# A change to a kernel

A Trainium2 kernel in Tile. Each change is traced through the code before it is run; then its result is given, and at the end why.

## The inputs

From the reference program:

~~~python
D_MODEL = 1024
BATCH = 1
SEQ = 256
DEPTH = 1
GRID_W = 64
N_MEM = 256
EPS = 1e-6
ATT_HEADS = 8
ATT_KV_HEADS = 2
ATT_HEAD_DIM = 64
ATT_WIDTH = ATT_HEADS * ATT_HEAD_DIM
KV_WIDTH = ATT_KV_HEADS * ATT_HEAD_DIM
ROPE_THETA = 10000.0
Q_BLOCK = 128
SGU_GROUPS = 4
SGU_WIDTH = 512
SGU_GROUP_CH = SGU_WIDTH // SGU_GROUPS
SGU_CHUNK = 128
IN_COLS = ATT_WIDTH + 2 * KV_WIDTH + 2 * SGU_WIDTH + 2 * D_MODEL
X_HEADS = 4
X_HEAD_DIM = 128
X_WIDTH = X_HEADS * X_HEAD_DIM
N_GROUPS = 4
EXPERTS_PER_GROUP = 4
N_EXPERTS = N_GROUPS * EXPERTS_PER_GROUP
TOP_K = 2
D_EXPERT = 512
DEPTH_2 = 2
N_MIXERS = 2
SB_HEADS = 16
SB_HEAD_DIM = D_MODEL // SB_HEADS
RET_HEADS = 8
RET_QK_DIM = D_MODEL // RET_HEADS
RET_V_DIM = 2 * RET_QK_DIM
RET_CHUNK = 128
ROPE_BASE = 10000.0
N_EXPERTS_2 = 16
EXPERTS_PER_GROUP_2 = N_EXPERTS_2 // N_GROUPS
D_EXPERT_2 = D_MODEL // 2
N_SB = (DEPTH_2 + 1) // 2
N_RET = DEPTH_2 // 2
DEEPNORM_ALPHA = (2 * DEPTH_2) ** 0.25
LN_EPS = 1e-5
def setup_inputs(seed=0):
    out = dict(first_inputs(seed))
    for name, value in second_inputs(seed + 1).items():
        if name != "x":
            out[name + "_2"] = value
    return out
def setup_inputs(seed=0):
    import zlib
    import numpy as np
    out = dict(_drawn_inputs(seed))
    spreads = {}
    factors = {'b_rg': 2.683, 'ret_gn_g_2': 8.0, 'router_b_2': 8.0}
    for name, (base, spread) in spreads.items():
        noise = np.random.default_rng([zlib.crc32(name.encode()), seed]).standard_normal(out[name].shape)
        drawn = base * np.exp(spread * noise) if base else spread * noise
        out[name] = __import__('jax').numpy.asarray(drawn.astype(out[name].dtype))
    for name, factor in factors.items():
        out[name] = (out[name] * factor).astype(out[name].dtype)
    return out
~~~

## The kernel

This version passes the check below. Parts that the changes do not touch are left out, as marked.

~~~python
from contextlib import ExitStack
import numpy as np
import concourse.bass as bass
from concourse import mybir
F32 = mybir.dt.float32
F32R = mybir.dt.float32r
I32 = mybir.dt.int32
AF = mybir.ActivationFunctionType
ALU = mybir.AluOpType
AX = mybir.AxisListType.X
PSUM = bass.MemoryType.PSUM
P = 128
D = 1024
EPS = 1e-6
# ... lines 15 to 44 stand in the diff
        t = self.k.b8(f"w{i}")
        self.k.nc.sync.dma_start(t[:], self.units[i][0])
        self.tiles.append(t)
    def fill(self, n, end=None):
        while len(self.tiles) - self.done < n and len(self.tiles) < (end or len(self.units)):
            self.load()
    def pop(self, ada):
        i = self.of[ada].pop(0)
        while len(self.tiles) <= i:
# ... lines 54 to 60 stand in the diff
        t = self.tiles[i]
        self.tiles[i] = None
        return t[:].rearrange("p (a b) -> p a b", a=4)
    def _split(self, i, h):
        k = self.k
        w = self.tiles[i][:, h * 1024 : (h + 1) * 1024]
        if h:
            self.tiles[i] = None
        hl = k.b8(f"hl{i}", F32R)
        wh, wl = hl[:, 0:1024], hl[:, 1024:2048]
        k.nc.scalar.copy(wh, w)
        k.nc.vector.tensor_sub(wl, w, wh.bitcast(F32))
        self.ready[i, h] = hl
    def split_ahead(self, n, h0=0):
        for j, i in enumerate(self.of[False][: n + 1]):
            if i >= len(self.tiles) or self.units[i][1] == "m":
                return
            for h in range(2):
                if n > 0:
                    if (i, h) not in self.ready:
                        self._split(i, h)
                    n -= 1
    def halves(self):
        i = self.pop(False)
        assert self.units[i][1] == "d", (i, self.units[i])
        for h in range(2):
            if (i, h) not in self.ready:
# ... lines 88 to 90 left out
            else:
                if (i, 1) not in self.ready:
                    self._split(i, 1)
                self.split_ahead(DEPTH - 1)
            yield self.ready.pop((i, h))
class Kernel:
    def __init__(self, ctx, tc, ap, dbg=None, stop=None):
        self.tc, self.nc, self.ap, self.dbg, self.stop = tc, tc.nc, ap, dbg, stop
# ... lines 99 to 105 stand in the diff
        self.auxp = mk("aux", 4, space=PSUM)
        self.n = 0
    def nm(self, s):
        self.n += 1
        return f"{s}_{self.n}"
    def b8(self, name, dt=F32, shape=(P, 2048)):
        return self.p8.tile(list(shape), dt, tag="b8", name=self.nm(name))
    def b4(self, name, dt=F32, shape=(P, 1024)):
        return self.p4.tile(list(shape), dt, tag="b4", name=self.nm(name))
    def b2(self, name, dt=F32, shape=(P, 512)):
        return self.p2.tile(list(shape), dt, tag="b2", name=self.nm(name))
    def sm(self, name, shape, dt=F32, tag=None, bufs=None):
        w = int(np.prod(shape[1:]))
        w = 1 << (w - 1).bit_length()
        if tag is None:
            tag, bufs = f"s{w}", bufs or (12 if w <= 32 else 3)
        return self.ps_.tile(list(shape), dt, tag=tag, name=self.nm(name), bufs=bufs or 2)
    def keep(self, name, shape, dt=F32):
        return self.pc.tile(list(shape), dt, tag=name, name=name)
    def mm(self, name="mm"):
        return self.mmp.tile([P, 512], F32, tag="mm", name=self.nm(name))
    def aux(self, name="ax"):
        return self.auxp.tile([P, 512], F32, tag="ax", name=self.nm(name))
    def dump(self, name, ap):
        if self.dbg is not None and name in self.dbg:
            self.nc.gpsimd.dma_start(self.dbg[name], ap)
    def cst(self, a, n=1):
        return self.C[:, a : a + n]
    def vec(self, a, n=1):
        return self.V[:, a : a + n]
    def tables(self, name):
        self.tc.keep_in_program_order(self.nc.scalar.preload_act_table_set(name))
# ... lines 138 to 150 left out
    def stats(self, x, name, st=None):
# ... lines 152 to 165 left out
    def rms(self, x, name, st=None):
        nc = self.nc
        mv = self.stats(x, name, st)
        ms = self.sm(name + "q", [P, 2])
# ... lines 170 to 172 left out
    def normed(self, x, name, st=None, out=None):
        nc = self.nc
        r = self.rms(x, name, st)
        xn = self.b8(name + "n") if out is None else out
        for t in range(2):
            nc.vector.tensor_scalar(xn[:, t * D : (t + 1) * D], x[:, t * D : (t + 1) * D], r[:, t : t + 1], None, ALU.mult)
        return xn
# ... lines 180 to 182 left out
    def trans(self, src, name, nk, scale=None, shift=None, parts=True, full=False):
        nc = self.nc
        H = L = Y = None
        if parts:
            H = self.b8(name + "H", F32R, (P, nk, 256)) if nk > 4 else self.b4(name + "H", F32R, (P, nk, 256))
            L = self.b8(name + "L", F32R, (P, nk, 256)) if nk > 4 else self.b4(name + "L", F32R, (P, nk, 256))
        if full:
            Y = self.b8(name + "Y", F32, (P, nk, 256))
# ... lines 191 to 217 left out
        for _ in gen:
# ... lines 219 to 222 left out
    def dense(self, H, L, nu, evac, k0=0, nk4=4, ncol=512, ps=None, begin=True, end=True):
# ... lines 224 to 227 left out
        for u in range(nu):
            for h, hl in enumerate(self.S.halves()):
# ... lines 230 to 232 left out
                first, last = begin and u == 0 and h == 0, end and u == nu - 1 and h == 1
# ... lines 234 to 244 left out
    def denseT(self, H, L, nu, evac):
        nc = self.nc
        ps = [self.mm("dt") for _ in range(4)]
        for u in range(nu):
            for h, hl in enumerate(self.S.halves()):
                wh = hl[:, :1024].rearrange("p (a b) -> p a b", a=2)
                wl = hl[:, 1024:].rearrange("p (a b) -> p a b", a=2)
                del hl
                first, last = u == 0 and h == 0, u == nu - 1 and h == 1
                for j in range(4):
                    o = ps[j][:, :256]
                    cs = slice(j * P, (j + 1) * P)
                    for c in range(2):
                        k = u * 4 + h * 2 + c
                        nc.tensor.matmul(o, wh[:, c, cs], H[:, k, :], start=(first and c == 0), stop=False)
                        nc.tensor.matmul(o, wh[:, c, cs], L[:, k, :], start=False, stop=False)
                        nc.tensor.matmul(o, wl[:, c, cs], H[:, k, :], start=False, stop=(last and c == 1))
                    if last:
                        evac(j, o)
                yield
    def setup(self):
        nc = self.nc
        self.C = self.keep("cst", [P, NCST])
        self.V = self.keep("vec", [P, NVEC])
        self.rows = self.keep("rows", [32, 512])
        self.x = self.b8("x")
        nc.sync.dma_start(self.x[:, :D], self.ap["x"][:P])
        nc.scalar.dma_start(self.x[:, D:], self.ap["x"][P:])
        nc.scalar.dma_start(self.V[:], self.ap["vec"])
# ... lines 274 to 279 stand in the diff
        m = self.sm(name + "m", [P, 2])
        nc.vector.tensor_reduce(m[:], s3, AX, ALU.max)
        nc.vector.tensor_scalar(m[:], m[:], -scale, None, ALU.mult)
        e = self.b2(name + "e")
        s = self.sm(name + "s", [P, 2])
        for i in range(2):
            nc.scalar.activation(e[:, i * 256 : (i + 1) * 256], ps[:, i * 256 : (i + 1) * 256], AF.Exp, bias=m[:, i : i + 1], scale=scale, accum_out=s[:, i : i + 1])
        r = self.sm(name + "r", [P, 2])
        nc.vector.reciprocal(r[:], s[:])
        for i in range(2):
            nc.vector.tensor_scalar(e[:, i * 256 : (i + 1) * 256], e[:, i * 256 : (i + 1) * 256], r[:, i : i + 1], None, ALU.mult)
        return e
    def probT(self, e, name):
        nc = self.nc
        ps = self.aux(name)
        for kt in range(2):
            for qt in range(2):
                nc.tensor.transpose(ps[:, (kt * 2 + qt) * P : (kt * 2 + qt + 1) * P], e[:, qt * 256 + kt * P : qt * 256 + (kt + 1) * P], self.ident)
        pt = self.b2(name + "T")
        nc.vector.tensor_copy(pt[:], ps[:])
        return pt
    def block1(self):
# ... lines 302 to 306 left out
        hH, hL, _ = self.T(lambda t, k: xn[:, t * D + k * P : t * D + (k + 1) * P], "h", 8, scale=lambda k: self.vec(V_GMIX + k))
# ... lines 308 to 342 left out
        for i, (h0, nh) in enumerate(((0, 8), (8, 2))):
            src = qk[:, :, h0 * 64 : (h0 + nh) * 64].rearrange("p t (h d) -> p t h d", d=64)
            dst = qr[:, :, h0 * 64 : (h0 + nh) * 64].rearrange("p t (h d) -> p t h d", d=64)
            for t in range(2):
                xe, xo = src[:, t, :, 0:32], src[:, t, :, 32:64]
# ... lines 348 to 359 left out
            def f(t, ps):
                nc.scalar.activation(uv[:, i, t, :], ps[:], AF.Gelu_apprx_tanh)
# ... lines 362 to 382 left out
            def f(t, ps):
                nc.scalar.activation(sig[i][:, t * D + n * 512 : t * D + (n + 1) * 512], ps[:], AF.Tanh, scale=0.5)
# ... lines 385 to 389 left out
        fill = gates()
# ... lines 391 to 422 left out
        sH, sL, _ = self.T(lambda t, k: yg[:, t * 512 + k * P : t * 512 + (k + 1) * P], "sg", 4)
        del vm, yg, uv
        def ev_y(i, n):
            def f(t, ps):
                o = sig[i][:, t * D + n * 512 : t * D + (n + 1) * 512]
                nc.vector.scalar_tensor_tensor(o, o, 1.0, ps[:], ALU.add, ALU.mult)
                if i == 1:
                    a = sig[0][:, t * D + n * 512 : t * D + (n + 1) * 512]
                    nc.gpsimd.tensor_add(a, a, o)
# ... lines 432 to 435 left out
        gH, gL, _ = self.T(lambda t, k: mn[:, t * D + k * P : t * D + (k + 1) * P], "g", 8, scale=lambda k: self.vec(V_GMEM + k))
# ... lines 437 to 439 left out
        mH, mL, _ = self.T(lambda t, k: m[:, t * D + k * P : t * D + (k + 1) * P], "m", 8, scale=0.5)
# ... lines 441 to 443 left out
            def f(t, ps):
                o = x[:, t * D + n * 512 : t * D + (n + 1) * 512]
                nc.vector.tensor_add(o, o, ps[:])
                self.part_stats(x, st, t, n)
            return f
        st = self.new_stats("xc")
# ... lines 450 to 461 left out
        cH, cL, _ = self.T(lambda t, k: xn[:, t * D + k * P : t * D + (k + 1) * P], "c", 8, scale=lambda k: self.vec(V_GCROSS + k))
# ... lines 463 to 476 left out
        fill = self.dense(gH, gL, 2, ev_cv)
# ... lines 478 to 484 left out
        for h in range(4):
            pt = pts.pop(0)
# ... lines 487 to 492 left out
        st = self.new_stats("xm")
# ... lines 494 to 501 left out
        st = self.sm("sgs", [P, 2, 6])
# ... lines 503 to 536 left out
        self.ada, self.ada_open = {}, []
# ... lines 538 to 553 left out
    def ada_post(self):
        nc = self.nc
        while self.ada_open:
            a, n, ps = self.ada_open.pop(0)
            tT = self.ada[a]
            part = self.b2("part")
            nc.scalar.copy(part[:], ps[:])
            del ps
            if n < 4:
                pt = self.aux("adt")
                for j in range(4):
                    nc.tensor.matmul(pt[:, j : j + 1], part[:, j * P : (j + 1) * P], self.cst(C_SELA), start=True, stop=True)
                b = self.vec(V_ADAB + a * 16 + n * 4, 4)
                o = tT[:, n * 4 : n * 4 + 4]
                if n < 2:
                    nc.vector.tensor_add(o, pt[:, :4], b)
                else:
                    nc.vector.scalar_tensor_tensor(o, pt[:, :4], 1.0, b, ALU.add, ALU.add)
                if n == 3:
                    if a:
                        q = self.sm("cmb", [P, 8])
                        nc.vector.tensor_mul(q[:], self.vec(V_LNB + 8 * (a - 1), 8), tT[:, 8:16])
                        nc.vector.tensor_add(tT[:, 0:8], tT[:, 0:8], q[:])
                    nc.vector.tensor_mul(tT[:, 8:16], tT[:, 8:16], self.vec(V_LNG + 8 * (a - 1) if a else V_GF, 8))
            else:
                pg = self.aux("adg")
                nc.tensor.matmul(pg[:32, :], self.sel(R_ADAG + 2 * a + n - 4), part[:], start=True, stop=True)
                nc.vector.tensor_add(self.rows[:], self.rows[:], pg[:32, :])
    def sel(self, r):
        return self.C[:, C_SELW + 31 - r : C_SELW + 63 - r]
    def row_tile(self, r, add=0.0):
# ... lines 585 to 596 left out
        for _ in range(n):
# ... lines 598 to 606 left out
    def first_max(self, L, n, key, name):
# ... lines 608 to 610 left out
        oh = self.sm(name + "o", [P, 2, n])
# ... lines 612 to 617 left out
    def route(self, lg, first):
# ... lines 619 to 624 left out
        else:
            el = lg[:, :, 0:16]
            m = self.sm("lm", [P, 2])
            nc.vector.tensor_reduce(m[:], el, AX, ALU.max)
# ... lines 629 to 632 left out
            nc.vector.tensor_reduce(s[:], pr[:], AX, ALU.add)
# ... lines 634 to 641 left out
            nc.vector.tensor_reduce(gs[:].rearrange("p t g -> p (t g)"), sums[:], AX, ALU.max)
            goh, _ = self.first_max(gs[:], 4, key4, "g")
        off = self.sm("of", [P, 2, 4])
        nc.vector.tensor_scalar(off[:], goh[:], BIG, -BIG, ALU.mult, ALU.add)
        ml = self.sm("ml", [P, 2, 16])
        for t in range(2):
            e3 = el[:, t].rearrange("p (g e) -> p g e", e=4)
            m3 = ml[:, t].rearrange("p (g e) -> p g e", e=4)
            nc.vector.tensor_mul(m3, e3, goh[:, t].unsqueeze(2).to_broadcast([P, 4, 4]))
            nc.vector.tensor_add(m3, m3, off[:, t].unsqueeze(2).to_broadcast([P, 4, 4]))
# ... lines 652 to 658 stand in the diff
        nc.vector.tensor_sub(w2[:], m2[:], m1[:])
        nc.scalar.activation(w2[:], w2[:], AF.Exp)
        w1 = self.sm("w1", [P, 2])
        nc.vector.tensor_scalar(w1[:], w2[:], 1.0, None, ALU.add)
        nc.vector.reciprocal(w1[:], w1[:])
        if first:
# ... lines 665 to 668 left out
            nc.vector.tensor_reduce(gv[:], ge[:], AX, ALU.add)
            nc.vector.reciprocal(gv[:], gv[:])
            nc.vector.tensor_mul(w1[:], w1[:], gv[:])
        nc.vector.tensor_mul(w2[:], w2[:], w1[:])
        cb = self.sm("cb", [P, 2, 16])
        tp = self.sm("ct", [P, 2, 16])
        nc.vector.tensor_mul(cb[:], o1[:], bc(w1, 16))
# ... lines 676 to 793 stand in the diff
                    pc = B["pc"]
                    nc.tensor.matmul(pc[:], PT[:, t * P : (t + 1) * P], yh[:], start=True, stop=False)
                    nc.tensor.matmul(pc[:], PT[:, t * P : (t + 1) * P], yl[:], start=False, stop=True)
                    a = x[:, t * D + n * 512 : t * D + (n + 1) * 512]
# ... lines 798 to 875 stand in the diff
        va = self.sm(name + "v", [P, 2])
        nc.vector.tensor_scalar(va[:], mv[:, :, 1], LN_EPS, None, ALU.add)
        rs = self.rsqrt(va[:], 2, name)
        for t in range(2):
            o = x[:, t * D : (t + 1) * D]
            nc.vector.tensor_scalar(o, o, mv[:, t, 0:1], rs[:, t : t + 1], ALU.subtract, ALU.mult)
    def last_norm(self, x, st, g, b):
# ... lines 883 to 885 left out
        nc.vector.tensor_scalar(va[:], mv[:, :, 1], LN_EPS, None, ALU.add)
        rs = self.rsqrt(va[:], 2, "nl")
        off = self.sm("nlo", [P, 1])
        nc.vector.scalar_tensor_tensor(off[:], mv[:, 1, 0:1], -1.0, rs[:, 1:2], ALU.mult, ALU.mult)
        for t, n in ((1, 1), (0, 0), (0, 1), (1, 0)):
            c = slice(n * 512, (n + 1) * 512)
            o = x[:, t * D + n * 512 : t * D + (n + 1) * 512]
            if (t, n) == (1, 1):
                nc.scalar.activation(o, o, AF.Identity, bias=off[:], scale=rs[:, 1:2])
                nc.gpsimd.tensor_mul(o, o, g[:, c])
                nc.gpsimd.tensor_add(o, o, b[:, c])
            else:
                nc.vector.scalar_tensor_tensor(o, o, mv[:, t, 0:1], g[:, c], ALU.subtract, ALU.mult)
                nc.vector.scalar_tensor_tensor(o, o, rs[:, t : t + 1], b[:, c], ALU.mult, ALU.add)
# ... lines 900 to 914 left out
    def stick(self, x, rows, gate):
        nc = self.nc
        tT = self.ada[0]
        hH, hL, _ = self.T(lambda t, k: x[:, t * D + k * P : t * D + (k + 1) * P], "b", 8, scale=lambda k: tT[:, 8 + k : 9 + k], shift=lambda k: tT[:, k : k + 1])
        self.ada_post()
        self.S.look = 7
# ... lines 921 to 924 left out
                def f(j, ps):
                    nc.scalar.activation(dst[:, i * 4 + j, :], ps, AF.Copy, scale=sc)
# ... lines 927 to 932 left out
        tri, ntri = self.cst(C_TRI, P), self.cst(C_NTRI, P)
# ... lines 934 to 989 left out
        fill = proj(1)
# ... lines 991 to 995 left out
        rows = None
        st = self.new_stats("n0")
        ps = [[self.mm("dn") for _ in range(2)] for _ in range(2)]
        def ev_r(n):
            def f(t, ps):
                self.residual(x, ps[:], gate, t, n)
                self.part_stats(x, st, t, n)
# ... lines 1003 to 1006 left out
        fill = half(0)
# ... lines 1008 to 1019 left out
        after = [self.row_tile(R_LNG), self.row_tile(R_LNB)]
        self.S.look = 11
# ... lines 1022 to 1057 left out
    def retain(self, x, rows):
        nc = self.nc
        tT = self.ada[2]
        hH, hL, _ = self.T(lambda t, k: x[:, t * D + k * P : t * D + (k + 1) * P], "e", 8, scale=lambda k: tT[:, 8 + k : 9 + k], shift=lambda k: tT[:, k : k + 1])
        self.ada_post()
        self.S.look = 5
# ... lines 1064 to 1070 left out
            def f(j, ps):
                held[j] = ps
                if j % 2:
                    a, b = held.pop(j - 1), ps
                    t1, t2 = self.b2("t1", F32, (P, 256)), self.b2("t2", F32, (P, 256))
                    oa, ob = dst[:, i * 4 + j - 1, :], dst[:, i * 4 + j, :]
                    nc.vector.tensor_mul(oa, a, cos[:])
                    nc.vector.tensor_mul(t1[:], b, sin[:])
                    nc.vector.tensor_mul(ob, b, cos[:])
                    nc.vector.tensor_mul(t2[:], a, sin[:])
                    nc.gpsimd.tensor_sub(oa, oa, t1[:])
                    nc.gpsimd.tensor_add(ob, ob, t2[:])
# ... lines 1083 to 1093 left out
        def sc(c, h0):
# ... lines 1095 to 1102 left out
            for i in range(2):
                pt = self.b2("rp", F32, (P, 384))
# ... lines 1105 to 1132 left out
        fill = proj(1)
# ... lines 1134 to 1161 left out
        fill = gates()
# ... lines 1163 to 1170 left out
        gate, g2, b2 = self.gate_row(2), self.row_tile(R_LNG + 4), self.row_tile(R_LNB + 4)
        TH, TL = [], []
        for b in range(2):
            H, L, _ = self.T(lambda t, k: o[t][:, b * D + k * P : b * D + (k + 1) * P], "q", 8, scale=lambda k: self.vec(V_GN + b * 8 + k))
# ... lines 1175 to 1184 left out
        st = self.new_stats("n2")
        def ev_r(n):
            def f(t, ps):
                self.residual(x, ps[:], gate, t, n)
                self.part_stats(x, st, t, n)
            return f
        for n in range(2):
            self.S.look = 8 + 3 * n
            self.do(self.dense(Cat(TH), Cat(TL), 4, ev_r(n)))
        return st, [g2, b2]
    def run(self):
# ... lines 1196 to 1200 left out
        self.S = Stream(self, plan, 6)
        self.S.fill(5)
        self.ada_init()
        st = self.block1()
        x = self.x
        held = {}
# ... lines 1207 to 1213 stand in the diff
        self.normed(x, "xf", st, out=x)
        st, (g, b) = self.stick(x, held.pop("r"), held.pop("g"))
        for i in range(2):
            self.lnexp()
            self.norm2(x, st, f"n{2 * i}")
            def done():
                nonlocal g, b
                self.affine(x, g, b, f"x_mix{i}")
                g = b = None
                if i == 0:
                    self.tabs = self.angles()
                return self.gate_row(2 * i + 1)
# ... lines 1226 to 1232 stand in the diff
                self.norm2(x, st, "n1")
                st, (g, b) = self.retain(x, held.pop("r"))
        self.last_norm(x, st, *held.pop("r"))
def _dense_units(W):
    K, N = W.shape
    return W.reshape(K // 512, 4, P, N // 512, 512).transpose(3, 0, 2, 1, 4).reshape(-1, P, 2048)
def _expert_units(G, U, Dn):
    def gu(W):
        return W.reshape(8, 2, 2, 4, P, 512).transpose(0, 2, 1, 4, 3, 5).reshape(8, 4, P, 2048)
    d = Dn.reshape(8, 2, 4, P, 2, 512).transpose(0, 4, 1, 3, 2, 5).reshape(8, 4, P, 2048)
    return np.concatenate([gu(G), gu(U), d], axis=1).reshape(96, P, 2048)
def _col(v):
    return v.reshape(-1, P).T
def constants():
    c = np.zeros((P, NCST), np.float32)
    i = np.arange(P)
# ... lines 1249 to 1257 stand in the diff
    c[:, C_INVF] = np.tile(inv.astype(np.float32), 2)
    rows = 256 // 64
    rid = np.repeat(np.arange(rows), 64).astype(np.float32)
    cid = np.tile(np.arange(64), rows).astype(np.float32)
    fr = (10000.0 ** (-np.arange(16, dtype=np.float32) / 16)).astype(np.float32)
    ang = np.concatenate([rid[:, None] * fr, cid[:, None] * fr], axis=-1).astype(np.float32)
# ... lines 1264 to 1266 left out
    c[:, C_KEY16 : C_KEY16 + 16] = 16 - np.arange(16)
    c[:, C_KEY4 : C_KEY4 + 4] = 4 - np.arange(4)
    c[:, C_ONE] = 1.0
    c[:, C_NONE] = -1.0
    lg = np.log(1.0 - np.exp2(-5.0 - np.arange(8)))
    d = np.arange(256)[None, :] - i[:, None]
    dec = np.where(d[:, None, :] >= 0, np.exp(np.maximum(d, 0)[:, None, :] * lg[None, :, None]), 0.0) * P ** -0.5
    return c, np.ascontiguousarray(dec.astype(np.float32).reshape(P, 2048))
def layout(a):
    f = lambda n: np.asarray(a[n])
    cst, decay = constants()
    perm = np.concatenate([np.arange(0, 64, 2), np.arange(1, 64, 2)])
    W = f("w_in")[0]
# ... lines 1280 to 1292 left out
    ada = np.concatenate([_dense_units(f("ada_w_2")[i, j]) for i in range(2) for j in range(2)])
    sb = f("sb_w_in_2")[0]
    s2 = np.concatenate([_dense_units(sb[:, o + 512 * i : o + 512 * i + 512]) for i in range(2) for o in (0, D, 2 * D)] + [_dense_units(f("sb_w_out_2")[0])[[0, 2, 1, 3]]])
    rw = f("ret_w_in_2")[0]
    rp = np.concatenate([np.concatenate([h * P + 64 * ab + np.arange(64) for h in (2 * c, 2 * c + 1)]) for c in range(4) for ab in range(2)])
    rq, rk, rv, rg = rw[:, :D][:, rp], rw[:, D : 2 * D][:, rp], rw[:, 2 * D : 4 * D], rw[:, 4 * D :]
    s3 = np.concatenate([_dense_units(m) for i in range(2) for m in (rq[:, 512 * i : 512 * i + 512], rk[:, 512 * i : 512 * i + 512], rv[:, D * i : D * i + D])] + [_dense_units(rg), _dense_units(f("ret_w_out_2")[0])])
    ins = {
        "x": f("x")[0], "mem": f("mem")[0], "cst": cst, "decay": decay,
        "pos": np.broadcast_to(f("positions_2")[0][None, :], (P, 256)),
        "w1": d1, "wa": ada, "w2": s2, "w3": s3,
        "e1": _expert_units(f("w_gate")[0], f("w_up")[0], f("w_down")[0]),
# ... lines 1305 to 1307 left out
    vec = np.zeros((P, NVEC), np.float32)
    for o, n in ((V_GMIX, "g_mix"), (V_GCROSS, "g_cross"), (V_GMEM, "g_mem"), (V_GMOE, "g_moe"), (V_C, "c_2")):
        vec[:, o : o + 8] = _col(f(n)[0])
    vec[:, V_GN : V_GN + 16] = _col(f("ret_gn_g_2")[0])
    vec[:, V_BS : V_BS + 4] = f("b_s")[0].T
    ab = f("ada_b_2").reshape(4, 3 * D)
# ... lines 1314 to 1321 stand in the diff
    ins["wst"] = f("w_s")[0].transpose(2, 0, 1).reshape(P, 512)
    ins["vec"] = vec
    rows = np.zeros((32, 512), np.float32)
    rows[R_GFINAL : R_GFINAL + 2] = f("g_final").reshape(2, 512)
    rows[R_LNG : R_LNG + 8] = f("ln_g_2").reshape(8, 512)
    rows[R_LNB : R_LNB + 8] = f("ln_b_2").reshape(8, 512)
# ... lines 1328 to 1334 stand in the diff
def order():
    plan, pos = [], {}
    def take(name, n, kind="d"):
        p = pos.get(name, 0)
        plan.extend((name, i, kind) for i in range(p, p + n))
        pos[name] = p + n
    ada = lambda n: take("wa", n, "a")
    ada(2)
    take("w1", 19)
    ada(4)
    take("w1", 10)
    ada(2)
    take("w1", 2)
    ada(8)
    take("e1", 96, "m")
    ada(4)
    take("w2", 12)
    for i in range(2):
        take("w2", 1)
        ada(4)
    take("w2", 2)
    ada(8)
# ... lines 1357 to 1383 left out
~~~

## The check

Each version is built for the chip and then run in the instruction-level simulator with its race detector on. The run must end, and the outputs must be finite and agree with the reference within bounds. A version can fail by a data race, a semaphore race, a deadlock, NaN or inf, wrong values, a read of memory that it has not written, or a refusal by the build. The simulator fills memory that was never written with NaN and refuses most reads of bytes that still belong to an earlier tile. Tile gives a tile its slot at its first write; tiles of one tag take their slots in the order in which the code first writes them, while other ready work may be reordered; a deadlock over slots is found when the kernel is built.

## Change 1, to the kernel above

~~~diff
--- before.py
+++ after.py
@@ -15,30 +15,33 @@
 LN_EPS = 1e-5
 ALPHA = float((2 * 2) ** 0.25)
 BIG = 1e30
+XP, NX = 5, 4
 DEPTH = 2
 RING = 15
 C_ID, C_TRI, C_NTRI, C_IOTA = 0, 128, 256, 384
-C_SLOT = 640
 C_SELA = 644
 C_INVF = 645
 C_COS, C_SIN = 646, 710
 C_KEY16, C_KEY4 = 774, 790
 C_ONE, C_NONE = 794, 795
 C_SELW = 796
-NCST = 859
+C_SELJ = 859
+C_UNIT = 891
+NCST = 907
 V_GMIX, V_GCROSS, V_GMEM, V_GMOE = 0, 8, 16, 24
 V_C, V_GN, V_BS = 32, 40, 56
 V_ADAB = 60
-V_WR1, V_WR2 = 124, 284
-V_GF = 412
-V_LNG, V_LNB = 420, 452
-NVEC = 484
+V_WR1, V_WR2 = 124, 380
+V_B1, V_B2 = 636, 637
+V_GF = 638
+V_LNG, V_LNB = 646, 678
+NVEC = 710
 R_GFINAL, R_LNG, R_LNB, R_ADAG, R_SGU, R_MISC = 0, 2, 10, 18, 26, 28
-M_B1, M_B2, M_GQ, M_GK = 0, 20, 36, 100
+M_GQ, M_GK = 0, 64
 class Stream:
     def __init__(self, k, units, look):
         self.k, self.units, self.look = k, units, look
-        self.tiles, self.ready, self.done = [], {}, 0
+        self.tiles, self.ready, self.done, self.end = [], {}, 0, None
         self.of = {w: [i for i, u in enumerate(units) if (u[1] == "a") == w] for w in (False, True)}
     def load(self):
         i = len(self.tiles)
@@ -54,7 +57,7 @@
             self.load()
         self.done += 1
         if self.look:
-            self.fill(self.look)
+            self.fill(self.look, self.end)
         return i
     def raw(self, ada=False):
         i = self.pop(ada)
@@ -99,7 +102,7 @@
         mk = lambda name, bufs, **kw: ctx.enter_context(tc.tile_pool(name=name, bufs=bufs, **kw))
         self.p8 = mk("p8", 18)
         self.p4 = mk("p4", 4)
-        self.p2 = mk("p2", 10)
+        self.p2 = mk("p2", 12)
         self.ps_ = mk("ps", 3)
         self.pc = mk("pc", 1)
         self.mmp = mk("mm", 4, space=PSUM)
@@ -274,6 +277,9 @@
         nc.scalar.dma_start(self.C[:], self.ap["cst"])
         nc.scalar.dma_start(self.rows[:], self.ap["rows"])
         self.ident = self.cst(C_ID, P)
+        self.tri = self.keep("tri", [P, 2 * P], F32R)
+        nc.gpsimd.tensor_copy(self.tri[:, :P], self.cst(C_TRI, P))
+        nc.gpsimd.tensor_copy(self.tri[:, P:], self.cst(C_ONE).to_broadcast([P, P]))
     def softmax(self, ps, scale, name):
         nc = self.nc
         s3 = ps[:].rearrange("p (a b) -> p a b", a=2)
@@ -652,7 +658,7 @@
         o1, m1 = self.first_max(ml[:], 16, key16, "e")
         nc.vector.scalar_tensor_tensor(ml[:], o1[:], -2 * BIG, ml[:], ALU.mult, ALU.add)
         o2, m2 = self.first_max(ml[:], 16, key16, "f")
-        sel = self.sm("sl", [P, 2, 16])
+        sel = self.sm("sl", [P, 2, 16], F32R)
         nc.vector.tensor_add(sel[:], o1[:], o2[:])
         yield sel
         w2 = self.sm("w2", [P, 2])
@@ -676,118 +682,96 @@
         nc.vector.tensor_mul(tp[:], o2[:], bc(w2, 16))
         nc.vector.tensor_add(cb[:], cb[:], tp[:])
         yield cb
-    def moe(self, xs, sc_v, sh_v, first, x, split_done=None, hook=None, st=None, tail=0, nada=(0, 0)):
-        nc, tc = self.nc, self.tc
-        S = self.S
+    def moe(self, xs, sc_v, sh_v, first, x, units, split_done=None, hook=None, st=None, tail=0, nada=(0, 0)):
+        nc, tc, S = self.nc, self.tc, self.S
         gate = None
         S.look = 0
-        S.fill(12 if first else 13)
+        S.fill(RING - 3 if first else RING - 2)
         col = lambda a: (lambda k: a[:, k : k + 1])
         self.ada_step(nada[0])
         _, _, Y = self.T(lambda t, k: xs[:, t * D + k * P : t * D + (k + 1) * P], "r", 8, scale=col(sc_v), shift=None if sh_v is None else col(sh_v), parts=False, full=True)
         self.ada_post()
         xh, xl = self.split_nat(xs, "xs")
         del xs
-        nr, v0, m0 = (20, V_WR1, M_B1) if first else (16, V_WR2, M_B2)
-        pl = self.aux("lg")
+        v0, b0 = (V_WR1, V_B1) if first else (V_WR2, V_B2)
+        ps, pl = self.aux("lp"), self.aux("lg")
+        for r in range(2):
+            for j in range(4):
+                k = 4 * r + j
+                nc.tensor.matmul(ps[32 * j : 32 * j + 32, :256], self.vec(v0 + 32 * k, 32), Y[:, k, :], start=(r == 0), stop=(r == 1), tile_position=(0, 32 * j))
+        del Y
+        part = self.b2("lpart", F32, (P, 256))
+        nc.vector.tensor_scalar(part[:], ps[:, :256], self.vec(b0), None, ALU.add)
         for t in range(2):
-            o = pl[:, t * 32 : t * 32 + nr]
-            for k in range(8):
-                nc.tensor.matmul(o, Y[:, k, t * P : (t + 1) * P], self.vec(v0 + k * nr, nr), start=(k == 0), stop=False)
-            nc.tensor.matmul(o, self.C[:32, C_ID + R_MISC : C_ID + R_MISC + 1].to_broadcast([32, P]), self.rows[:, m0 : m0 + nr], start=False, stop=True)
-        del Y
+            nc.tensor.matmul(pl[:, t * 32 : (t + 1) * 32], part[:, t * P : (t + 1) * P], self.cst(C_SELJ, 32), start=True, stop=True)
         S.fill(RING)
         self.ada_step(nada[1])
         lg = self.sm("lg", [P, 2, 32])
-        nc.vector.tensor_copy(lg[:, :, :nr], pl[:, :64].rearrange("p (t n) -> p t n", t=2)[:, :, :nr])
+        nc.vector.tensor_copy(lg[:], pl[:, :64].rearrange("p (t n) -> p t n", t=2))
         r = self.route(lg, first)
         sel = next(r)
         pp = self.aux("pos")
-        nc.tensor.matmul(pp[:, 0:16], self.cst(C_TRI, P), sel[:, 0, :], start=True, stop=True)
-        nc.tensor.matmul(pp[:, 16:32], self.cst(C_TRI, P), sel[:, 1, :], start=True, stop=False)
-        nc.tensor.matmul(pp[:, 16:32], self.cst(C_ONE).to_broadcast([P, P]), sel[:, 0, :], start=False, stop=True)
-        nc.tensor.matmul(pp[:, 32:48], self.cst(C_ONE).to_broadcast([P, P]), sel[:, 0, :], start=True, stop=False)
-        nc.tensor.matmul(pp[:, 32:48], self.cst(C_ONE).to_broadcast([P, P]), sel[:, 1, :], start=False, stop=True)
+        tri, ones = self.tri[:, :P], self.tri[:, P:]
+        for o, ms in ((0, ((tri, 0),)), (16, ((tri, 1), (ones, 0))), (32, ((ones, 0), (ones, 1)))):
+            for i, (m, t) in enumerate(ms):
+                nc.tensor.matmul(pp[:, o : o + 16], m, sel[:, t, :], start=(i == 0), stop=(i == len(ms) - 1))
         pm = self.sm("pm", [P, 2, 16], tag="pm")
-        nc.vector.scalar_tensor_tensor(pm[:], pp[:, 0:32].rearrange("p (t e) -> p t e", t=2), 1.0, sel[:], ALU.add, ALU.mult)
+        nc.vector.scalar_tensor_tensor(pm[:], pp[:, 0:32].rearrange("p (t e) -> p t e", t=2), 1.0, sel[:].bitcast(F32), ALU.add, ALU.mult)
         nc.vector.tensor_scalar(pm[:], pm[:], -1.0, None, ALU.add)
-        cn = self.sm("cn", [P, 8])
-        nc.vector.tensor_reduce(cn[:], pp[:, 32:48].rearrange("p (a b) -> p a b", b=2), AX, ALU.max)
-        ci = self.sm("ci", [P, 8], I32, tag="ci")
-        nc.vector.tensor_copy(ci[:], cn[:])
-        pt = self.aux("pT")
-        for t in range(2):
-            nc.tensor.transpose(pt[:16, t * P : (t + 1) * P], pm[:, t, :], self.ident)
-        pmT = self.sm("pmT", [16, 256], tag="pmT")
-        nc.vector.tensor_copy(pmT[:], pt[:16, :256])
-        cb = self.sm("cbk", [P, 2, 16], tag="cbk")
-        nc.vector.tensor_copy(cb[:], next(r)[:])
-        self.tables("silu_and_others")
-        self.ada_post()
-        def prep(p, j, B, wsl):
-            e0, n = 2 * p, len(B["xt"])
-            O, ne = B["O"], 2 * len(B["xt"])
-            nc.vector.tensor_tensor(
-                O[:], pm[:, :, e0 : e0 + ne].unsqueeze(3).to_broadcast([P, 2, ne, 64]),
-                self.cst(C_IOTA + 64 * j, 64).unsqueeze(1).unsqueeze(1).to_broadcast([P, 2, ne, 64]), ALU.is_equal)
-            o2 = O[:].rearrange("p t e s -> p t (e s)")
-            m, w = 4 // n, 128 * n
+        def dispatch(O, xts, px):
+            n = len(xts)
+            m, w = 4 // n, P * n
             for k0 in range(0, 8, m):
-                ps = self.aux("px") if B["px"] is None else B["px"][k0 // m % 2]
+                ps = px(k0 // m)
                 for c in range(m):
                     k = k0 + c
                     q = ps[:, c * w : (c + 1) * w]
                     for t in range(2):
                         ww = slice(t * D + k * P, t * D + (k + 1) * P)
-                        nc.tensor.matmul(q, xh[:, ww], o2[:, t, :], start=(t == 0), stop=False)
-                        nc.tensor.matmul(q, xl[:, ww], o2[:, t, :], start=False, stop=(t == 1))
-                for i, xt in enumerate(B["xt"]):
+                        nc.tensor.matmul(q, xh[:, ww], O[:, t, :], start=(t == 0), stop=False)
+                        nc.tensor.matmul(q, xl[:, ww], O[:, t, :], start=False, stop=(t == 1))
+                for i, xt in enumerate(xts):
                     xo = xt[:, k0 : k0 + m, :]
                     ip = ps[:].rearrange("p (c s) -> p c s", c=m)[:, :, i * P : (i + 1) * P]
                     nc.vector.tensor_mul(xo, ip, sc_v[:, k0 : k0 + m].unsqueeze(2).to_broadcast([P, m, P]))
                     if sh_v is not None:
                         nc.gpsimd.tensor_add(xo, xo, sh_v[:, k0 : k0 + m].unsqueeze(2).to_broadcast([P, m, P]))
-            pw = B["ph"]
-            for i in range(n):
-                q = pw[:, i * 16 : (i + 1) * 16]
-                for t in range(2):
-                    nc.tensor.matmul(q, o2[:, t, i * P : (i + 1) * P].bitcast(F32), cb[:, t, :], start=(t == 0), stop=(t == 1))
-            for i in range(n):
-                c = i * 16 + e0 + 2 * i
-                nc.vector.tensor_copy(wsl[:64, i : i + 1], pw[:64, c : c + 1])
-                nc.vector.tensor_copy(wsl[64:, i : i + 1], pw[64:, c + 1 : c + 2])
-        def times(xt, mat, ps):
+        def prod(out, lhs, ws, c, start, stop):
+            if len(ws) == 1:
+                nc.tensor.matmul(out, lhs, ws[0][:, c, :], start=start, stop=stop)
+                return
+            for e in range(2):
+                nc.tensor.matmul(out[64 * e : 64 * e + 64, :], lhs[:, 64 * e : 64 * e + 64], ws[e][:, c, :], start=start, stop=stop, tile_position=(0, 64 * e))
+        def times(xt, get, ps):
             for kh in range(2):
-                ws = mat(kh)
+                ws = get()
                 for c in range(4):
                     k = kh * 4 + c
-                    for e in range(2):
-                        nc.tensor.matmul(ps[64 * e : 64 * e + 64, :], xt[:, k, 64 * e : 64 * e + 64], ws[e][:, c, :], start=(k == 0), stop=(k == 7), tile_position=(0, 64 * e))
-        def hidden(hid, pu, hT, B):
-            nc.vector.tensor_mul(hid, hid, pu[:])
-            ps = B["ph"]
+                    prod(ps[:], xt[:, k, :], ws, c, k == 0, k == 7)
+                del ws
+        def hidden(hid, pu, hT, ps):
+            nc.vector.tensor_mul(hid[:], hid[:], pu[:])
             for c in range(4):
                 nc.tensor.transpose(ps[:, c * P : (c + 1) * P], hid[:, c * P : (c + 1) * P], self.ident)
-            nc.scalar.copy(hT, ps[:])
-        def down(p, j, hT, wsl, d, B, last=False):
-            e0 = 2 * p
-            pP, PT = B["pP"], B["PT"]
-            for e in range(2):
-                nc.tensor.matmul(pP[64 * e : 64 * e + 64, :256], self.C[:16, C_ID + e0 + e : C_ID + e0 + e + 1].to_broadcast([16, 64]), pmT[:], start=True, stop=True, tile_position=(0, 64 * e))
-            nc.vector.tensor_scalar(PT[:], pP[:, :256], self.cst(C_SLOT + j), None, ALU.is_equal)
+            nc.scalar.copy(hT[:], ps[:])
+        def back(O, o0, PT, ps):
+            for t in range(2):
+                nc.tensor.transpose(ps[:, t * P : (t + 1) * P], O[:, t, o0 : o0 + P].bitcast(F32), self.ident)
+            nc.scalar.copy(PT[:], ps[:, :256])
+        def down(hT, get, w, PT, B, last=False):
             for n in range(2):
-                ws = d(n)
+                ws = get()
                 py = B["py"][n]
                 for c in range(4):
-                    for e in range(2):
-                        nc.tensor.matmul(py[64 * e : 64 * e + 64, :], hT[:, c * P + 64 * e : c * P + 64 * e + 64], ws[e][:, c, :], start=(c == 0), stop=(c == 3), tile_position=(0, 64 * e))
+                    prod(py[:], hT[:, c * P : (c + 1) * P], ws, c, c == 0, c == 3)
+                del ws
                 yh, yl = B["yh"][n], B["yl"][n]
                 if gate is None:
-                    nc.scalar.activation(yh[:], py[:], AF.Copy, scale=wsl)
-                    nc.vector.scalar_tensor_tensor(yl[:], py[:], wsl, yh[:].bitcast(F32), ALU.mult, ALU.subtract)
+                    nc.scalar.activation(yh[:], py[:], AF.Copy, scale=w)
+                    nc.vector.scalar_tensor_tensor(yl[:], py[:], w, yh[:].bitcast(F32), ALU.mult, ALU.subtract)
                 else:
                     y = B["y"]
-                    nc.vector.scalar_tensor_tensor(y[:], py[:], wsl, gate[:, n * 512 : (n + 1) * 512], ALU.mult, ALU.mult)
+                    nc.vector.scalar_tensor_tensor(y[:], py[:], w, gate[:, n * 512 : (n + 1) * 512], ALU.mult, ALU.mult)
                     nc.scalar.copy(yh[:], y[:])
                     nc.vector.tensor_sub(yl[:], y[:], yh[:].bitcast(F32))
                 for t in range(2):
@@ -798,78 +782,125 @@
                     nc.vector.tensor_add(a, a, pc[:])
                     if last:
                         self.part_stats(x, st, t, n)
-        def units():
-            got = {}
-            def f(i):
-                if i not in got:
-                    got[i] = (S.raw(), S.raw())
-                return got[i]
-            return f
-        end = S.of[False][95] + 1 + tail
-        S.fill(RING, end)
-        xts = wsl = None
+        def tiles():
+            return {
+                "py": [self.mm("py") for _ in range(2)], "pc": self.mm("pc"), "y": None if gate is None else self.b2("y"),
+                "yh": [self.b2("yh", F32R) for _ in range(2)], "yl": [self.b2("yl", F32R) for _ in range(2)],
+            }
+        def pair_prep(p, cb):
+            O = self.b2("O", F32R, (P, 2, 256))
+            nc.vector.tensor_tensor(
+                O[:].rearrange("p t (e s) -> p t e s", e=4), pm[:, :, 2 * p : 2 * p + 4].unsqueeze(3).to_broadcast([P, 2, 4, 64]),
+                self.cst(C_IOTA, 64).unsqueeze(1).unsqueeze(1).to_broadcast([P, 2, 4, 64]), ALU.is_equal)
+            xts = [self.b4("XT", F32, (P, 8, P)) for _ in range(2)]
+            dispatch(O, xts, lambda k: self.aux("px"))
+            return O, xts
+        def slot_weights(p, O, cb):
+            wsl, pw = self.sm("ws", [P, 2], tag="ws"), self.aux("pw")
+            for i in range(2):
+                for t in range(2):
+                    nc.tensor.matmul(pw[:, i * 16 : (i + 1) * 16], O[:, t, i * P : (i + 1) * P].bitcast(F32), cb[:, t, :], start=(t == 0), stop=(t == 1))
+            for i in range(2):
+                c = i * 16 + 2 * (p + i)
+                nc.vector.tensor_copy(wsl[:64, i : i + 1], pw[:64, c : c + 1])
+                nc.vector.tensor_copy(wsl[64:, i : i + 1], pw[64:, c + 1 : c + 2])
+            return wsl
+        O, xts = pair_prep(0, None)
+        cb = self.sm("cbk", [P, 2, 16], tag="cbk")
+        nc.vector.tensor_copy(cb[:], next(r)[:])
+        self.tables("silu_and_others")
+        self.ada_post()
+        need, base = self.sm("need", [P, 16], tag="need"), self.sm("base", [P, 16], tag="base")
+        t0, tot, ci = self.sm("nd", [P, 16]), self.sm("nt", [P, 1]), self.sm("ci", [P, 1], I32, tag="ci")
+        nc.vector.tensor_scalar(need[:], pp[:, 32:48], 64.5, None, ALU.is_gt)
+        nc.vector.tensor_scalar(t0[:], pp[:, 32:48], 192.5, None, ALU.is_gt)
+        nc.vector.tensor_add(need[:], need[:], t0[:])
+        nc.vector.tensor_reduce(tot[:], need[:], AX, ALU.add)
+        nc.vector.tensor_copy(ci[:], tot[:])
+        nc.vector.tensor_scalar(base[:], need[:], 0.0, 64.0, ALU.mult, ALU.add)
+        def extra(X):
+            key, oh, m = X["k"], X["oh"], X["m"]
+            nc.vector.tensor_scalar(key[:], need[:], 0.5, None, ALU.is_gt)
+            nc.vector.tensor_mul(key[:], key[:], self.cst(C_KEY16, 16))
+            nc.vector.tensor_reduce(m[:, 0:1], key[:], AX, ALU.max)
+            nc.vector.tensor_scalar(oh[:], key[:], m[:, 0:1], None, ALU.is_equal)
+            nc.vector.tensor_mul(key[:], oh[:], self.cst(C_UNIT, 16))
+            nc.vector.tensor_reduce(m[:, 1:2], key[:], AX, ALU.add)
+            nc.vector.tensor_copy(X["ui"][:], m[:, 1:2])
+            nc.vector.tensor_mul(key[:], oh[:], base[:])
+            nc.vector.tensor_reduce(m[:, 2:3], key[:], AX, ALU.add)
+            o2 = oh[:].unsqueeze(1).to_broadcast([P, 2, 16])
+            nc.vector.tensor_mul(X["q"][:], pm[:], o2)
+            nc.vector.tensor_reduce(m[:, 4:6], X["q"][:], AX, ALU.add)
+            nc.vector.tensor_scalar(m[:, 4:6], m[:, 4:6], m[:, 2:3], None, ALU.subtract)
+            nc.vector.tensor_mul(X["q"][:], cb[:], o2)
+            nc.vector.tensor_reduce(m[:, 6:8], X["q"][:], AX, ALU.add)
+            nc.vector.tensor_sub(need[:], need[:], oh[:])
+            nc.vector.scalar_tensor_tensor(base[:], oh[:], 128.0, base[:], ALU.mult, ALU.add)
+            u = nc.values_load(X["ui"][0:1, 0:1], engines=[mybir.EngineType.SP], min_val=0, max_val=85)
+            W = X["W"]
+            loads = iter(range(6))
+            def get():
+                i = next(loads)
+                w = W[i % len(W)]
+                nc.sync.dma_start(w[:], units[2 * i :][bass.ds(u, 1)].rearrange("a p c -> p (a c)"))
+                return (w[:].rearrange("p (a b) -> p a b", a=4),)
+            O, xt = X["O"], X["xt"]
+            nc.vector.tensor_tensor(O[:], m[:, 4:6].unsqueeze(2).to_broadcast([P, 2, P]), self.cst(C_IOTA, P).unsqueeze(1).to_broadcast([P, 2, P]), ALU.is_equal)
+            dispatch(O, [xt], lambda k: X["px"][k])
+            pw = X["px"][0]
+            for t in range(2):
+                nc.tensor.matmul(pw[:, 0:1], O[:, t, :].bitcast(F32), m[:, 6 + t : 7 + t], start=(t == 0), stop=(t == 1))
+            nc.vector.tensor_copy(m[:, 3:4], pw[:, 0:1])
+            times(xt, get, X["pg"])
+            nc.scalar.activation(X["hid"][:], X["pg"][:], AF.Silu)
+            times(xt, get, X["pg"])
+            hidden(X["hid"], X["pg"], X["hT"], X["px"][1])
+            back(O, 0, X["PT"], X["px"][0])
+            down(X["hT"], get, m[:, 3:4], X["PT"], X)
+        def extras():
+            X = dict(
+                tiles(), k=self.sm("xk", [P, 16]), oh=self.sm("xo", [P, 16]), m=self.sm("xm", [P, 8]), ui=self.sm("xu", [P, 1], I32),
+                q=self.sm("xq", [P, 2, 16]), O=self.b2("Ox", F32R, (P, 2, P)), xt=self.b4("XTx", F32, (P, 8, P)),
+                px=[self.aux("px") for _ in range(2)], pg=self.mm("pg"), hid=self.b2("hid"), hT=self.b2("hT"),
+                PT=self.b2("PT", F32R, (P, 256)), W=[self.b8("wx") for _ in range(NX)])
+            more = nc.values_load(ci[0:1, 0:1], min_val=0, max_val=7)
+            with ExitStack() as inner:
+                for n in range(7):
+                    inner.enter_context(tc.If(more > n))
+                    extra(X)
+        two = lambda: (S.raw(), S.raw())
+        S.end = S.of[False][95] + 1 + tail
+        S.look = RING
+        S.fill(RING, S.end)
+        wsl = None
         for p in range(8):
-            g, u, d = units(), units(), units()
-            pg = self.mm("pg")
             if p % 2 == 0:
-                xts, wsl = [self.b4("XT", F32, (P, 8, P)) for _ in range(2)], self.sm("ws", [P, 2], tag="ws")
-                prep(p, 0, {"O": self.b2("O", F32R, (P, 2, 4, 64)), "xt": xts, "px": None, "ph": self.aux("ph")}, wsl)
-            xt, ws = xts[p % 2], wsl[:, p % 2 : p % 2 + 1]
-            hid, hT = self.b2("hid"), self.b2("hT")
-            times(xt, g, pg)
+                if p:
+                    O, xts = pair_prep(p, cb)
+                wsl = slot_weights(p, O, cb)
+            pg, pu, hid, hT, PT = self.mm("pg"), self.mm("pu"), self.b2("hid"), self.b2("hT"), self.b2("PT", F32R, (P, 256))
+            times(xts[p % 2], two, pg)
             nc.scalar.activation(hid[:], pg[:], AF.Silu)
             if p == 0 and split_done is not None:
                 gate = split_done()
-            X = {
-                "O": self.b2("Ox", F32R, (P, 2, 2, 64)), "xt": [self.b4("XTx", F32, (P, 8, P))],
-                "px": [self.aux("px") for _ in range(2)], "ph": self.aux("ph"),
-            }
-            hx, wx = self.sm("hx", [P, 3, 512], tag="hx", bufs=1), self.sm("wx", [P, 3], tag="wx")
-            more = nc.values_load(ci[0:1, p : p + 1], min_val=0, max_val=256)
-            def extra_gate(j):
-                prep(p, j, X, wx[:, j - 1 : j])
-                times(X["xt"][0], g, pg)
-                nc.scalar.activation(hx[:, j - 1, :], pg[:], AF.Silu)
-            with tc.If(more > 64):
-                with tc.If(more > 128):
-                    extra_gate(2)
-                    extra_gate(3)
-                extra_gate(1)
-            del g
-            S.fill(RING, end)
-            pu = self.mm("pu")
-            X["ph"] = self.aux("ph")
-            times(xt, u, pu)
-            hidden(hid[:], pu, hT[:], X)
-            X.update({
-                "PT": self.b2("PT", F32R, (P, 256)), "pP": self.aux("pP"), "y": None if gate is None else self.b2("y"),
-                "py": [self.mm("py") for _ in range(2)], "pc": self.mm("pc"),
-                "yh": [self.b2("yh", F32R) for _ in range(2)], "yl": [self.b2("yl", F32R) for _ in range(2)],
-            })
-            d(0), d(1)
-            def extra(j):
-                if j > 1:
-                    prep(p, j, X, wx[:, j - 1 : j])
-                times(X["xt"][0], u, pu)
-                hidden(hx[:, j - 1, :], pu, hx[:, j - 1, :], X)
-                down(p, j, hx[:, j - 1, :], wx[:, j - 1 : j], d, X)
-            with tc.If(more > 64):
-                extra(1)
-                with tc.If(more > 128):
-                    extra(2)
-                    extra(3)
-            del u
-            B = {k: X[k] for k in ("PT", "pP", "y", "py", "pc", "yh", "yl")}
-            X = None
-            S.fill(RING - 4, end)
+            if p == XP - 1:
+                S.look = RING - NX
+            times(xts[p % 2], two, pu)
+            back(O, p % 2 * P, PT, self.aux("pP"))
+            hidden(hid, pu, hT, self.aux("ph"))
+            del pg, pu, hid
             if p == 7:
                 del xh, xl
                 if hook is not None:
                     hook()
-            down(p, 0, hT[:], ws, d, B, p == 7)
-            del B, d, pg, pu, hid, hT, xt
-            if p < 7:
-                S.fill(RING, end)
+            down(hT, two, wsl[:, p % 2 : p % 2 + 1], PT, tiles(), p == 7)
+            del hT, PT
+            if p == XP - 1:
+                extras()
+                S.look = RING
+                S.fill(RING, S.end)
+        S.end = None
     def norm2(self, x, st, name):
         nc = self.nc
         mv = self.stats(x, name, st)
@@ -1207,7 +1238,7 @@
         def rows1():
             held["r"], held["g"] = [self.row_tile(R_GFINAL)], self.gate_row(0)
         sx, st = st, self.new_stats("xf")
-        self.moe(self.normed(x, "xm", sx), self.vec(V_GMOE, 8), None, True, x, hook=rows1, st=st, tail=6, nada=(4, 4))
+        self.moe(self.normed(x, "xm", sx), self.vec(V_GMOE, 8), None, True, x, ap["e1"], hook=rows1, st=st, tail=6, nada=(4, 4))
         self.dump("x_moe1", x[:])
         self.lnexp()
         self.ada_step(4)
@@ -1226,7 +1257,7 @@
             def rows2():
                 held["r"] = [self.row_tile(R_LNG + 4 * i + 2), self.row_tile(R_LNB + 4 * i + 2)]
             st = self.new_stats("xe")
-            self.moe(x, self.ada[2 * i + 1][:, 8:16], self.ada[2 * i + 1][:, 0:8], False, x, split_done=done, hook=rows2, st=st, tail=0 if i else 8, nada=(4, 0 if i else 4))
+            self.moe(x, self.ada[2 * i + 1][:, 8:16], self.ada[2 * i + 1][:, 0:8], False, x, ap[f"e{2 + i}"], split_done=done, hook=rows2, st=st, tail=0 if i else 8, nada=(4, 0 if i else 4))
             self.lnexp()
             if i == 0:
                 self.ada_step(4)
@@ -1249,9 +1280,9 @@
     c[:, C_ID : C_ID + P] = np.eye(P)
     c[:, C_TRI : C_TRI + P] = i[:, None] < i[None, :]
     c[:, C_NTRI : C_NTRI + P] = -(i[:, None] >= i[None, :]).astype(np.float32)
-    c[:, C_IOTA : C_IOTA + 256] = np.arange(256)
-    for j in range(4):
-        c[:, C_SLOT + j] = i % 64 + 64 * j
+    c[:, C_IOTA : C_IOTA + 128] = np.arange(128)
+    c[:, C_SELJ : C_SELJ + 32] = i[:, None] % 32 == np.arange(32)
+    c[:, C_UNIT : C_UNIT + 16] = np.arange(16) // 2 * 12 + np.arange(16) % 2
     c[0::32, C_SELA] = 1.0
     c[0::32, C_SELW + 31] = 1.0
     inv = 1.0 / (10000.0 ** (np.arange(0, P, 2, dtype=np.float32) / np.float32(P)))
@@ -1314,8 +1345,10 @@
     for i in range(4):
         vec[:, V_ADAB + 16 * i : V_ADAB + 16 * i + 16] = _col(ab[i, : 2 * D])
     r1 = np.concatenate([f("w_rg")[0], f("w_re")[0]], axis=1)
-    vec[:, V_WR1 : V_WR1 + 160] = r1.reshape(8, P, 20).transpose(1, 0, 2).reshape(P, 160)
-    vec[:, V_WR2 : V_WR2 + 128] = f("router_w_2").reshape(8, P, 16).transpose(1, 0, 2).reshape(P, 128)
+    for o, w, b, bs in ((V_WR1, r1, V_B1, ("b_rg", "b_re")), (V_WR2, f("router_w_2"), V_B2, ("router_b_2",))):
+        n = w.shape[1]
+        vec[:, o : o + 256].reshape(P, 8, 32)[:, :, :n] = w.reshape(8, P, n).transpose(1, 0, 2)
+        vec[:n, b] = np.concatenate([f(q).reshape(-1) for q in bs])
     vec[:, V_GF : V_GF + 8] = _col(f("g_final"))
     for o, n in ((V_LNG, "ln_g_2"), (V_LNB, "ln_b_2")):
         vec[:, o : o + 32] = _col(f(n).reshape(4 * D))
@@ -1328,7 +1361,6 @@
     rows[R_ADAG : R_ADAG + 8] = ab[:, 2 * D :].reshape(8, 512)
     rows[R_SGU], rows[R_SGU + 1] = f("sgu_ln_g")[0], f("sgu_ln_b")[0]
     m = rows[R_MISC]
-    m[0:4], m[4:20], m[20:36] = f("b_rg")[0], f("b_re")[0], f("router_b_2")
     m[M_GQ : M_GQ + 64], m[M_GK : M_GK + 64] = f("g_q")[0][perm], f("g_k")[0][perm]
     ins["rows"] = rows
     return {k: np.ascontiguousarray(v) for k, v in ins.items()}
~~~

### Trace

1. The hunks in order.
- Constants: XP=5, NX=4; C_SELJ 859..891, C_UNIT 891..907; V_WR1 124..380, V_WR2 380..636, V_B1/V_B2 at 636/637; M_GQ, M_GK move to 0, 64.
- Stream: a field `end`, used by `pop`.
- Pool p2 goes from 10 to 12 slots.
- `setup`: kept F32R tile `tri` [128,256], written by two GpSimd copies.
- `route`: `sel` becomes F32R.
- `moe`: router logits by column tiles (`lp`, `lg`, `lpart`); F32R prefix matmuls into `pp`; `dispatch`, `prod`, `back`, `down`; `need`/`base`; `extra` under seven nested Ifs with indexed weight DMAs; a new main loop.
- `run`: passes `ap["e1"]`, `ap["e2"]`, `ap["e3"]`.
- Host tables follow the new offsets.

2. Offsets. 124+256=380, 380+256=636, V_GF 638+8=646, +32=678, +32=710=NVEC. 859+32=891, +16=907=NCST. Does the host write through `vec[:, o:o+256].reshape(P,8,32)` land in `vec`? Splitting the contiguous last axis of a slice gives a view, so it does. C_IOTA now holds only 0..127; the new reads take 64 or 128 columns. Readers in omitted attention code are left out.

3. SBUF per partition. p8 18×8192=147456; p4 4×4096=16384; p2 12×2048=24576; C 3628, V 2840, rows 2048, tri 1024. That sums to 197956. Growth is 4096+1024+192+904=6216, and 256 for the tags `need` and `base`; `hx` (6144) and the `pmT` tag (2×1024) go. The net change is negative.

4. Router. Matmul r, j writes partitions 32j..32j+32 of `ps`, start at r=0. The Trainium skill, PSUM — Partial Sum Buffer, says a first matmul clears bits only on the quadrants it writes, so the four groups coexist. All 128 partitions × 256 columns get written; padded weight columns are zero. `part` adds the bias, nonzero only on partitions below n. SELJ sums partitions with equal p%32, so the bias enters once. `pl[:, :64]` is fully written, and `lg` copies all 32 columns.

5. Prefix counts. Groups at columns 0, 16, 32 of `pp` run one after another, each complete before the next start. `sel` and `tri` are both written as F32R by an engine; values 0/1 survive rounding. `tri` is SBUF-only, so GpSimd may write it. `pm` is position for chosen tokens, −1 otherwise.

6. aux slots (4). `pp` stays live until the `need` lines. After it: `px` ×4 in `pair_prep(0)`, then `adt`/`adg`. The readers of `px` need no further aux slot, so the slots left can rotate and suffice. `need` reads depend only on `pp`, so its release closes no cycle. In `extra`, `px` takes 2 slots.

7. mm slots (4). Main loop: `pg` freed by Silu, `pu` by `hidden`, then py, py, pc. In `extras`: py×2, pc, `pg` = 4, exactly the pool. Pair 4's `down` releases its tiles without needing the If block.

8. p4 slots (4). At p=4 `xts` holds XT4 (spent) and XT5 (live into p=5); `XTx` makes 3. At p=6 two new ones appear while XT5 is spent. Where the row tiles of `hook` live is left out; at p=7 XT6 is spent, XT7 live.

9. p2 slots (12). Live across the If: `O` of pair 4/5, possibly `gate`, possibly `self.tabs` (pools left out). In `extras`: y, yh×2, yl×2, Ox, hid, hT, PT = 9. Known total 10, at most 2 spare. In `slot_weights` and `back`, `O` is read for both pairs, p%2·128.

10. p8 slots (18). x, xh, xl take 3; RING=15 makes 18. `pop` now refills on each `raw`: after popping, loaded−done =15, while the two popped tiles still await their matmuls. Is this a deadlock? A new load waits for a slot; popped tiles are loaded earlier and read by matmuls needing no p8 slot, so they release. At p=4 `S.look = RING - NX` = 11 is set before `pu`; that pair still pops 4+4=8 units: outstanding falls 15→14→13→12→11, then holds at 11. At `extras`: 3+11+4=18. The count matches. The 11 prefetched tiles are written before the W tiles in tag order and need only spent slots.

11. Unit order. Layout per pair: 0..3 gate (kh, e), 4..7 up, 8..11 down (n, e). `times` calls `two` twice, `down` twice: 12 pops in that order, `ws[e]` is expert e. Indexed load: `units[2*i:][ds(u,1)]` is unit u+2i with u=(e//2)·12+e%2: i=0,1 gate halves, 2,3 up halves, 4,5 down. Maximum 85+10=95; the slice for i=5 has 86 entries. In bounds. Loads 4 and 5 reuse W[0], W[1] after their matmul readers, a dependency Tile tracks.

12. `need`. Count 65..192 gives 1 (slots 64..191), above 192 gives 2 (192..319 covers 255). Is `max_val=7` enough? 512 assignments; each first unit costs at least 65 tokens, 7×65=455, 8×65=520>512. A double costs 193>130. So at most 7. `base` = 64.

13. One `extra` trip, expert 3 with count 100. `key` = 13 at column 3, zero where need is 0; the max is positive since the If ran, so `oh` is unique. u=13, base 64. `m[:,4:6]` = pm−64: unselected −65, slots under 64 negative, 64..99 map to 0..35. `O` is a 0/1 match. `need` drops to 0, base to 192. Columns of `m`: 0,1,2 written before use, 6:8 before the weight matmul, 3 before `down`. Empty slots get weight 0 and finite inputs; PT rows for them are zero.

14. PSUM reuse in `extra`. `px[0]`, `px[1]`: n=1, m=4, index k0//4 in {0,1}, all 512 columns written. `pw[:,0:1]` starts fresh, fp32 operands via bitcast. `pg` is read by Silu, then restarted at k==0 for the up product. `back` transposes fp32 into columns 0..256 and copies exactly those into F32R `PT`; out is [slots, tokens], the lhsT `down` wants.

15. Tiles first written inside an If. All `X` tiles are written and read only within the nested blocks, so a skipped block leaves no outside reader. `ui` is rewritten each trip after SP's register load; whether Tile tracks that load as a read is builder behaviour, not printed. Trip n+1's write sits in a deeper If, behind all of trip n's code. How Tile places slots whose tiles are never touched outside the block is likewise not printed.

16. Ordering of `x`. `split_done` runs at p=0; xh, xl hold the pre-affine copy. Extras add into `x` at p=4, before `part_stats` at p=7. `del xh, xl` at p=7 follows their last use at p=6. `tc`, `st` and `gate` are bound.

17. Weighing. No traced line yields a certain fault. The tight places are slot counts: p8 exactly 18, mm exactly 4, p2 10 of 12 known, with omitted holders; an excess would show as a build deadlock. Next comes a builder refusal of the F32R GpSimd copy or the indexed DMA. The riskiest new access is the four `wx` tiles inside the If, closed by `S.look = RING - NX`. The forecast is a pass.

Verdict before the run: it passes the check (chance of passing: 62 in 100).

### Result

The version deadlocked.

~~~text
DeadlockException: Deadlock detected!
Tile hl147_723_4460 (needed by I-4461, InstTensorCopy from kernel.py::74) is waiting for a slot of tag 'b8' of pool 'p8' (bufs=18); all of that tag's slots are held by bH_695_4377, bL_696_4378, w147_659_4211, w148_660_4221, w149_677_4318, w150_678_4320, w151_679_4322, w152_680_4324, w153_681_4326, w154_682_4328, w155_683_4330, w156_684_4332, w157_685_4334, w158_686_4336, w159_687_4342, w160_689_4349, w161_690_4355, x_1_79.
If the tiles on a line above must be live at the same time, raise bufs= for their tag or give some of them another tag.
  line 1412, in kernel: with tile.TileContext(nc) as tc:
~~~

## Trying a fix

The message names 18 holders of `b8`: `x`, `bH`, `bL` and the fifteen weights w147 to w161, so `hl147`, the split of w147, finds no slot. The plan puts 47 units before `e1`; `e1` is 47 to 142, and `tail=6` stops `moe` at 148. The old `moe` left `S.look` at 0, so the following `ada_step(4)` consumed 143 to 146 without refilling. The change's `S.look = RING` after `extras()` outlives `moe`, while `S.end = None` lifts the bound: those pops refill to fifteen, w147 to w161. `stick` lowers `look` to 7 only afterwards, and that frees nothing. The repair must close the lookahead with the bound. Doing so at the end of `moe` also covers the `ada_step(4)` before `retain`; the ring inside `moe` stays unchanged.

~~~diff
--- before.py
+++ after.py
@@ -901,5 +901,5 @@
                 S.look = RING
                 S.fill(RING, S.end)
-        S.end = None
+        S.look, S.end = 0, None
     def norm2(self, x, st, name):
         nc = self.nc
~~~

After the first `moe`, units through 148 are loaded; `ada_step(4)` then leaves only w147 and w148, so `bH`, `bL` and `x` make five holders and `hl147` has room. `stick` and `retain` set their own lookahead before their projections. Inside `moe` nothing moves. The remaining risk is a fault this one hid: the later `moe` calls add `gate` and `y` to tight p2 and p4 counts, and the nested If blocks have not yet been simulated. Chance of passing: 73 in 100.

The patched version passed the check.

The run confirms that closing the lookahead at exit clears the deadlock; it was not run on a chip. The patch cures the fault and gives up only prefetch past `tail` during `ada_step(4)`. That "`ada_step(4)` consumed 143 to 146" rests on a left-out body, though the listed holders fit it. `self.S.look = 0` in `run`, before each `self.ada_step(4)`, would be another place, but it was not run. The five holders named before the run are the count before the first pop of `stick`: after `self.S.look = 7` that pop refills up to w154, so a split made in `halves` meets eleven holders, still fewer than 18.

## Why change 1 failed

The deciding rule comes from the message: a tag whose slots are all held cannot place one more tile until a holder is released. Here no holder can go first: in `halves`, w147 is let go only once its second half has been split, and the later units wait behind it.

On a chip. The build stops while the instructions are being ordered, so no program exists and nothing reaches a chip.

The trace in hindsight. Step 10 counted p8 only inside `moe`: "At `extras`: 3+11+4=18. The count matches." That arithmetic holds, but no step visited the exit of `moe`. The trace did not check that the stream state after the call was as before the change.

The diff shows `S.look = RING` set twice and still in force on exit, beside `S.end = None`. It also shows `self.ada_step(4)` three lines after the call. `order()` gives the unit numbers, `trans` shows `bH` and `bL`, and `_split` shows the further `b8` tile. If `ada_step(4)`, whose body is left out, refills through `pop`, the count past the call is 15+1+2+1=19 for 18 slots.

Step 17's "No traced line yields a certain fault" was no ground for a pass, since the exit was untraced. It named p8 as a tight place, rightly, but its choice of the four `wx` tiles as the riskiest new access was wrong: no `wx` tile is among the listed holders, and the patched version passes with those tiles unchanged.

To carry over. When a change sets a prefetch depth or bound on a shared stream object inside a function, check the values left at exit. Then recount the tag's slots at the next pops and allocations after the call, not only inside it.
